# A change to a kernel

A Trainium2 kernel in Tile for eight cores. Each change is traced through the code before it is run; then its result is given, and at the end why.

## The inputs

From the reference program:

~~~python
D_MODEL = 1024
BATCH = 1
SEQ = 256
DEPTH = 2
CHUNK = 64
Q_BLOCK = 128
D_FF = 2816
NORM_EPS = 1e-6
A_HEADS = 4
A_QK_DIM = 64
A_V_DIM = 2 * A_QK_DIM
A_WIDTH = A_HEADS * A_V_DIM
A_COLS = 3 * A_WIDTH
B_HEAD_DIM = 64
B_WIDTH = D_MODEL - A_WIDTH
B_HEADS = B_WIDTH // B_HEAD_DIM
B_DECAY_RANK = 64
B_A_RANK = 64
B_GATE_RANK = 128
B_VRES_RANK = 32
B_LN_EPS = 64e-5
B_COLS = 3 * B_WIDTH + B_DECAY_RANK + B_A_RANK + B_GATE_RANK
B_SPLITS = [B_WIDTH, 2 * B_WIDTH, 3 * B_WIDTH, 3 * B_WIDTH + B_DECAY_RANK,
            3 * B_WIDTH + B_DECAY_RANK + B_A_RANK]
EVEN_IN = A_COLS + B_COLS
C_HEADS = 4
C_QK_DIM = D_MODEL // C_HEADS
C_V_DIM = 2 * C_QK_DIM
C_QK_WIDTH = C_HEADS * C_QK_DIM
C_V_WIDTH = C_HEADS * C_V_DIM
ODD_IN = 2 * C_QK_WIDTH + 2 * C_V_WIDTH
N_EVEN = (DEPTH + 1) // 2
N_ODD = DEPTH // 2
kernel_name = 'hybrid_diffattn_rwkv7_retention_macaron'
~~~

The reference program's inputs, by name, type and shape, before any split over the cores:

~~~text
x: bfloat16 [1, 256, 1024]
norms: bfloat16 [2, 6, 1024]
ffn_wgu: bfloat16 [2, 2, 1024, 5632]
ffn_wd: bfloat16 [2, 2, 2816, 1024]
even_w_in: bfloat16 [1, 1024, 3328]
even_w_out: bfloat16 [1, 1024, 1024]
diff_lam: bfloat16 [1, 4, 64]
diff_subln: bfloat16 [1, 128]
rwkv_mu: bfloat16 [1, 1792]
rwkv_vec: bfloat16 [1, 7, 512]
rwkv_w_up: bfloat16 [1, 64, 512]
rwkv_a_up: bfloat16 [1, 64, 512]
rwkv_g_up: bfloat16 [1, 128, 512]
rwkv_v0: bfloat16 [0, 512]
rwkv_v_down: bfloat16 [0, 512, 32]
rwkv_v_up: bfloat16 [0, 32, 512]
odd_w_in: bfloat16 [1, 1024, 6144]
odd_w_out: bfloat16 [1, 2048, 1024]
~~~

## The kernel

This version passes the check below. Parts that the changes do not touch are left out, as marked.

~~~python
import math
import numpy as np
import ml_dtypes
import concourse.bass as bass
import concourse.tile as tile
from concourse import mybir
BF = mybir.dt.bfloat16
F32 = mybir.dt.float32
I32 = mybir.dt.int32
A = mybir.AluOpType
AF = mybir.ActivationFunctionType
NR = 8
SEQ = 256
D = 1024
T = 128
KT = 8
# ... lines 17 to 19 left out
def input_shard_spec():
    ax = ("core_a", "core_b", "hbm")
    return {
        "ffn_wd": (None, None, ax, None),
        "odd_w_out": (None, ax, None),
        "rwkv_w_up": (None, None, ax),
        "rwkv_a_up": (None, None, ax),
        "rwkv_g_up": (None, None, ax),
        "rwkv_vec": (None, None, ax),
    }
def _shared_consts():
# ... lines 31 to 44 stand in the diff
    i = np.arange(SEQ, dtype=np.float64)
    dist = np.abs(i[:, None] - i[None, :])
    allowed = (i[None, :] // 64) <= (i[:, None] // 64)
    for c in range(NR):
# ... lines 49 to 54 left out
        dm = np.where(allowed, np.exp(math.log(g) * dist), 0.0) / 16.0
# ... lines 56 to 60 left out
class Conductor:
    def __init__(self, filler):
        self.streams, self.events, self.pe, self.filler = [], {}, 0.0, filler
    def add(self, gen, ready):
        self.streams.append([gen, ready, None])
    def run(self):
        self.streams += self.events.pop("stopped", [])
        while self.streams:
# ... lines 69 to 87 left out
            elif r[0] == "wait":
# ... lines 89 to 98 left out
class K:
    def __init__(self, tc, ins, outs):
        self.tc, self.nc, self.ins, self.outs = tc, tc.nc, ins, outs
    def wt(self, H, shape, dt, tag, bufs=1):
        return self.work.tile(shape, dt, tag=f"{tag}{H}", name=f"{tag}{H}", bufs=bufs)
    def pmm(self, H, dt=F32):
        return self.ps.tile([128, 512 if dt is F32 else 1024], dt, tag=f"mm{H}", name=f"mm{H}", bufs=2)
    def pst(self, H, dt=F32):
        return self.ps.tile([128, 512 if dt is F32 else 1024], dt, tag=f"st{H}", name=f"st{H}", bufs=1)
    def pat(self, H, dt=F32):
        return self.ps.tile([128, 512 if dt is F32 else 1024], dt, tag="at", name="at", bufs=1)
    def rsq(self, H, src, parts, n, scale, eps, tag):
        nc = self.nc
        ln = self.wt(H, [128, n], F32, tag + "l")[0:parts, :]
        out = self.wt(H, [128, n], F32, tag + "o")[0:parts, :]
        if eps is None:
            nc.scalar.activation(ln, src, AF.Ln, scale=scale)
        else:
            nc.scalar.activation(ln, src, AF.Ln, scale=scale, bias=eps[0:parts, :])
        nc.scalar.activation(out, ln, AF.Exp, scale=-0.5)
        return out
    def sigm(self, out, src, tmp, nbias=None, scale=-1.0):
        nc = self.nc
        if nbias is None:
            nc.scalar.activation(tmp, src, AF.Exp, scale=scale)
        else:
            nc.scalar.activation(tmp, src, AF.Exp, scale=scale, bias=nbias)
        n = tmp.shape[0]
        nc.scalar.activation(tmp, tmp, AF.Ln, bias=self.one1[0:n, :])
        nc.scalar.activation(out, tmp, AF.Exp, scale=-1.0)
    def wdma(self, out, in_):
        i = self.nc.sync.dma_start(out=out, in_=in_)
        if self.paced is not None:
            if len(self.paced) >= 3:
                self.tc.add_manual_dep(
                    i.ins, self.paced[-3].ins.name,
                    mybir.DependencyInfo(mybir.DependencyClass.Sync, mybir.DependencyReason.DATA),
                    reason="pace weight loads")
            self.paced.append(i)
    def load_all(self):
        nc, ins, W, C = self.nc, self.ins, self.wp, self.cp
# ... lines 140 to 146 stand in the diff
        nc.scalar.dma_start(out=sc[:, 0:512], in_=shared[:, 0:512])
        nc.scalar.dma_start(out=nrow[:], in_=ins["norms"].rearrange("l i (k p) -> (l i k) p", p=128))
        nc.scalar.dma_start(out=xa[1][:], in_=ins["x"][0, 128:256, :])
        pid = nc.sync.partition_id()
        h = pid // 2
        m = pid % 2
        self.wgu, self.wd = {}, {}
        self.paced = None
        def ffn_gu(l, i, split):
            wg = W.tile([128, KT, 2 * FF], BF, tag="wgu", name=f"wgu{l}{i}", bufs=2)
# ... lines 157 to 171 left out
        for H in range(2):
            self.wdma(out=xo[16 * H:16 * H + 16, :], in_=ins["x"][0, bass.ds(pid * 16 + 128 * H, 16), :])
        ffn_d(0, 0)
        prow = C.tile([32, 128], BF, name="prow")
# ... lines 176 to 194 stand in the diff
        self.wdma(out=pc[:], in_=percore[bass.ds(pid, 1), :, :].rearrange("o p c -> p (o c)"))
        self.biasA, self.biasB = pc[:, 0:128], pc[:, 128:384]
        self.dmask = [pc[:, 384:512], pc[:, 512:640]]
        lamr = C.tile([1, 256], BF, name="lamr")
# ... lines 199 to 217 stand in the diff
            s = src[0, :, 3072:3328] if off is None else src[0, :, bass.ds(off, n)]
            self.wdma(out=we[:, :, dst:dst + n], in_=s.rearrange("(k p) c -> p k c", p=128))
        self.we = we
        woe = W.tile([128, D], BF, name="woe")
        self.wdma(out=woe[0:64, :], in_=ins["even_w_out"][0, bass.ds(pid * 64, 64), :])
        self.wdma(out=woe[64:128, :], in_=ins["even_w_out"][0, bass.ds(512 + pid * 64, 64), :])
# ... lines 224 to 229 left out
        self.wdma(out=woo[:], in_=ins["odd_w_out"][0].rearrange("(j p) c -> p j c", p=128))
# ... lines 231 to 239 left out
    def prep_small(self):
        nc, C, W = self.nc, self.cp, self.work
# ... lines 242 to 248 left out
    def prep_x(self):
        nc, C = self.nc, self.cp
# ... lines 251 to 254 left out
        for H in range(2):
# ... lines 256 to 259 left out
            nc.scalar.activation(x2[:], x[:], AF.Square)
            self.x2.append(x2)
    def prep_even(self):
        nc, C, W = self.nc, self.cp, self.work
        pt = self.pat(1, BF)
# ... lines 265 to 282 stand in the diff
        nc.vector.tensor_mul(lp[:, 0, :], lr[:, 0, :], lr[:, 1, :])
        nc.vector.tensor_mul(lp[:, 1, :], lr[:, 2, :], lr[:, 3, :])
        ls = C.tile([1, 2], F32, name="ls")
        nc.vector.reduce_sum(ls[:], lp[:], axis=mybir.AxisListType.X)
        nc.scalar.activation(ls[:], ls[:], AF.Exp)
        lam = C.tile([1, 1], F32, name="lam")
        nc.vector.scalar_tensor_tensor(lam[:], ls[:, 1:2], -1.0, ls[:, 0:1], A.mult, A.add)
        nc.vector.tensor_scalar(lam[:], lam[:], -1.0, -0.2, A.mult, A.add)
        onef = C.tile([1, 128], F32, name="onef")
        nc.vector.memset(onef[:], 1.0)
        pl = self.pat(1)
        nc.tensor.matmul(pl[:, 0:1], lhsT=onef[:], rhs=lam[:], start=True, stop=True)
# ... lines 295 to 301 stand in the diff
        x = self.xin[H]
        sq = self.work.tile([128, D], BF, tag="junk", name="fsq")
        ss = self.wt(H, [128, 1], F32, "fss")
        nc.scalar.activation(sq[:], x[:], AF.Square, accum_out=ss[:])
        rs = self.rsq(H, ss[:], 128, 1, 1.0 / D, self.eps6, "fr")
# ... lines 307 to 322 left out
    def mmk(self, out, w, c0, n, h):
        for k in range(KT):
            self.nc.tensor.matmul(out, lhsT=w[:, k, c0:c0 + n], rhs=h(k), start=(k == 0), stop=(k == KT - 1))
    def out_proj(self, H, lhs_list, rhs_list, extra=None):
# ... lines 327 to 329 left out
        for hb in range(2):
            ps = self.pmm(H)
# ... lines 332 to 347 left out
    def exchange_rs(self, key, part, n=128):
        cc = self.cc
        land = self.lands[key]
        lv = land[:].rearrange("p (r f) -> p r f", r=NR)
        sem = self.sems.pop(0)
        inc = cc.remote_dma_broadcast_einops(lv, part[:], remote_sem=sem, rearrange="R p S f -> S p R f")
        cc.wait_inc(sem, inc, acquire=[land[:]])
        return lv
    def exchange_ag(self, key, src, n):
        cc = self.cc
        land = self.lands[key]
        lv = land[:].rearrange("p (r f) -> p r f", r=NR)
        sem = self.sems.pop(0)
        inc = cc.remote_dma_broadcast_einops(lv, src, remote_sem=sem, repeat="R p f -> S p R f")
        cc.wait_inc(sem, inc, acquire=[land[:]])
        return lv
    def reduce_norm(self, H, lv, gi, gnext, key, scale=None):
# ... lines 365 to 372 left out
        S = self.wt(H, [128, KT, 48], BF, "S48")
# ... lines 374 to 384 left out
        ps = self.pat(H)
# ... lines 386 to 390 left out
        rs = self.rsq(H, ps[:, 0:16], 128, 16, 1.0 / D, self.eps6, "r1")
# ... lines 392 to 405 left out
        xg = self.wt(H, [128, KT, 16], F32, "xg")
        gb2 = self.g[:, gnext[0], gnext[1], :].unsqueeze(2).to_broadcast([128, KT, 16])
        nc.vector.tensor_tensor(xg[:], x[:], gb2, A.mult)
        hs = self.wt(H, [128, KT, 16], BF, "hs")
        nc.vector.tensor_tensor(hs[:], xg[:], rs2.unsqueeze(1).to_broadcast([128, KT, 16]), A.mult)
# ... lines 411 to 417 stand in the diff
        yield (300, 2300 + 1700)
        return lambda k: hv[:, :, k, :]
    def ffn(self, l, i, h, H):
# ... lines 421 to 441 left out
        part = yield from self.out_proj(H, [wd[0:sz, j, :] for j, sz in enumerate(FSZ)],
                                        [act[0:sz, j, :] for j, sz in enumerate(FSZ)])
# ... lines 444 to 469 stand in the diff
        pscs = self.pat(H)
        for mp in range(2):
            psc = pscs[:, mp * 256:mp * 256 + 256]
            for kb in range(nk):
                nc.tensor.matmul(psc[:, kb * 128:(kb + 1) * 128], lhsT=qk[64 * mp:64 * mp + 64, 0, :],
                                 rhs=self.kT[kb][64 * mp:64 * mp + 64, :], start=True, stop=True)
            s = self.wt(H, [128, 256], F32, "s")[:, 0:nk * 128]
            nc.vector.scalar_tensor_tensor(s, psc[:, 0:nk * 128], 0.125, bias, A.mult, A.add)
# ... lines 478 to 484 stand in the diff
            rc = self.wt(H, [128, 1], F32, f"rc{mp}")
# ... lines 486 to 495 stand in the diff
        for kb in range(nk):
            nc.tensor.transpose(ptp[:, kb * 128:(kb + 1) * 128], p[:, kb * 128:(kb + 1) * 128], self.ident[:])
        pT = self.wt(H, [128, 256], BF, "pT")[:, 0:nk * 128]
        nc.scalar.copy(pT, ptp[:, 0:nk * 128])
        yield (64 * nk, 600)
# ... lines 501 to 504 left out
        sq = self.wt(H, [128, 128], BF, "asq")
# ... lines 506 to 509 left out
        rs = self.rsq(H, ss[:], 128, 1, 1.0 / 128, self.eps6, "ar")
        dg = self.wt(H, [128, 128], BF, "dg")
        nc.vector.tensor_scalar(dg[:], self.ident[:], rs, None, A.mult)
        yield (64 * nk, 2000)
        pr = self.pat(H)
        nc.tensor.matmul(pr[0:64, 0:128], lhsT=oa[:], rhs=dg[:], start=True, stop=True)
# ... lines 516 to 750 stand in the diff
        qk = E.tile([128, 4, T], BF, name=f"oqk{H}")
        ps = self.pmm(H)
        for c in range(4):
            self.mmk(ps[:, c * 128:(c + 1) * 128], wo, c * 128, 128, h)
# ... lines 755 to 769 left out
        sg = self.wt(H, [128, 256], F32, "e0")
        self.sigm(sg[:], psg[:, 0:256], sg[:])
        nc.vector.tensor_tensor(sg[:], sg[:], psg[:, 0:256], A.mult)
        nk = H + 1
        if H == 1:
            yield ("wait", "oqk0")
# ... lines 776 to 785 left out
        py = self.pmm(H)
# ... lines 787 to 790 left out
        sq = self.wt(H, [128, 2, T], BF, "pT")
        nc.scalar.activation(sq[:].rearrange("p a t -> p (a t)"), py[:, 0:256], AF.Square)
        yield (128 * nk, 500)
        pq = self.pst(H)
# ... lines 795 to 801 left out
        lv = self.exchange_rs(("r", 1, 1, H), part, 144)
        yield (512, 2500)
        return lv
    def odd_scale(self, H):
        def go(lv):
# ... lines 807 to 815 left out
            rs = self.rsq(H, sp[:].rearrange("p h t -> p (h t)"), 128, 64, 1.0 / 512, self.eps6, "or")
# ... lines 817 to 829 left out
    def finish(self, H):
        nc, W = self.nc, self.work
# ... lines 832 to 839 left out
        lv = self.exchange_ag(("a", 1, 2, H), o[:], 128)
        dst = self.outs[0][0, H * 128:(H + 1) * 128, :].rearrange("(r t) (k d) -> (t k) r d", t=16, k=KT)
        (nc.sync if H == 0 else nc.scalar).dma_start(out=dst, in_=lv)
    def run(self):
        from contextlib import ExitStack
        tc, nc = self.tc, self.nc
        with ExitStack() as st:
# ... lines 847 to 855 left out
            for l in range(2):
                for s in range(3):
                    for H in range(2):
                        n = NR * (144 if (l == 1 and s == 1) else 128)
                        self.lands["r", l, s, H] = self.lp.tile([128, n], BF, name=f"lr{l}{s}{H}")
                    for H in range(2):
# ... lines 862 to 867 stand in the diff
                self.sems = list(cc.sems)
                cst = self.cp.tile([128, 3], F32, name="cst")
                for i, val in enumerate((1.0, 1e-6, 64e-5)):
                    nc.vector.memset(cst[:, i:i + 1], val)
                self.one1, self.eps6, self.eps5 = (cst[:, i:i + 1] for i in range(3))
# ... lines 873 to 875 left out
                self.mixT = [self.ep.tile([128, T], BF, name=f"mix{H}") for H in range(2)]
                cond = Conductor(self.keep_warm)
                self.dummy = self.ps.tile([128, 512], F32, tag="dm", name="dm", bufs=1)
                cond.add(self.main(0), 4500)
                cond.add(self.main(1), 7000)
                with tc.manual_schedule(engines=MANUAL):
                    cond.run()
# ... lines 883 to 895 stand in the diff
        return lv
    def keep_warm(self, gap):
        for _ in range(int(gap * FILL / 230)):
            self.nc.tensor.matmul(self.dummy[:], lhsT=self.ident, rhs=self.sc[:, 0:512], start=True, stop=True)
    def main(self, H):
        h = yield from self.first_h(H)
        for l in range(2):
# ... lines 903 to 912 stand in the diff
            else:
                lv = yield from self.odd(H, h)
            h = yield from self.reduce_norm(H, lv, (l, 3), (l, 4), (l, 1), self.odd_scale(H) if l else None)
            lv = yield from self.ffn(l, 1, h, H)
            h = yield from self.reduce_norm(H, lv, (l, 5), (1, 0) if l == 0 else None, (l, 2))
# ... lines 918 to 920 left out
~~~

## The check

Each version is built for the chip and then run in the instruction-level simulator with its race detector on. The run must end, and the outputs must be finite and agree with the reference within bounds. A version can fail by a data race, a semaphore race, a deadlock, NaN or inf, wrong values, a read of memory that it has not written, or a refusal by the build. The simulator fills memory that was never written with NaN and refuses most reads of bytes that still belong to an earlier tile. Tile gives a tile its slot at its first write; tiles of one tag take their slots in the order in which the code first writes them, while other ready work may be reordered; a deadlock over slots is found when the kernel is built.

## Change 1, to the kernel above

~~~diff
--- before.py
+++ after.py
@@ -31,14 +31,14 @@
     p = np.arange(128)
     ident = np.eye(128, dtype=np.float32)
     ones = np.ones((128, 128), np.float32)
-    cent = np.zeros((128, 64), np.float32)
-    cent[:64] = np.eye(64) - 1.0 / 64
+    blk64 = (p[:, None] // 64 == p[None, :] // 64).astype(np.float32)
+    cent = ident - blk64 / 64
     strict_u = (p[:, None] < p[None, :]).astype(np.float32)
     incl_u = (p[:, None] <= p[None, :]).astype(np.float32)
     strict_l = strict_u.T
     blk16 = (p[:, None] // 16 == p[None, :] // 16).astype(np.float32)
     parts = [ident, ones, cent, strict_u, incl_u, strict_l, strict_u * blk16, strict_l * blk16]
-    parts.append(strict_l * (1 - blk16))
+    parts += [strict_l * (1 - blk16), blk64]
     return np.concatenate(parts, axis=1).astype(ml_dtypes.bfloat16)
 def _core_consts():
     out = np.zeros((NR, 128, 640), np.float32)
@@ -140,7 +140,7 @@
         shared = nc.inline_tensor(_shared_consts(), name="shared_consts")
         percore = nc.inline_tensor(_core_consts(), name="core_consts")
         xa = [self.work.tile([128, D], BF, tag="big", name=f"xin{H}", bufs=4) for H in range(2)]
-        sc = C.tile([128, 1088], BF, name="sc")
+        sc = C.tile([128, 1280], BF, name="sc")
         nrow = C.tile([96, 128], BF, name="nrow")
         xo = C.tile([32, D], BF, name="xo")
         nc.sync.dma_start(out=xa[0][:], in_=ins["x"][0, 0:128, :])
@@ -176,19 +176,18 @@
         nc.gpsimd.memset(prow[:], 0.0)
         mu = ins["rwkv_mu"]
         q = nc.sync
-        self.wdma(out=prow[0:1, 0:64], in_=mu[0:1, bass.ds(pid * 64, 64)])
-        self.wdma(out=prow[0:1, 64:128], in_=mu[0:1, bass.ds(512 + pid * 64, 64)])
-        self.wdma(out=prow[1:2, 0:64], in_=mu[0:1, bass.ds(1024 + pid * 64, 64)])
-        self.wdma(out=prow[1:2, 64:128], in_=mu[0:1, 1536:1600])
-        self.wdma(out=prow[2:3, 0:64], in_=mu[0:1, 1600:1664])
-        self.wdma(out=prow[3:4, :], in_=mu[0:1, 1664:1792])
-        self.wdma(out=prow[4:11, 0:64], in_=ins["rwkv_vec"][0, :, :])
-        self.wdma(out=prow[11:12, 0:64], in_=ins["diff_subln"][0:1, bass.ds(m * 64, 64)])
-        wup = C.tile([128, 64], BF, name="wup")
-        aup = C.tile([64, 64], BF, name="aup")
+        two = lambda ap, n: ap.unsqueeze(1).to_broadcast([n, 2, 64])
+        for i in range(3):
+            self.wdma(out=prow[i:i + 1, :].rearrange("o (a c) -> o a c", a=2),
+                      in_=two(mu[0:1, bass.ds(512 * i + pid * 64, 64)], 1))
+        self.wdma(out=prow[3:5, :], in_=mu[0:1, 1536:1792].rearrange("o (a c) -> (o a) c", a=2))
+        self.wdma(out=prow[5:12, :].rearrange("o (a c) -> o a c", a=2), in_=two(ins["rwkv_vec"][0, :, :], 7))
+        self.wdma(out=prow[12:13, 0:64], in_=ins["diff_subln"][0:1, bass.ds(m * 64, 64)])
+        wup = C.tile([64, 64], BF, name="wup")
+        aup = C.tile([128, 64], BF, name="aup")
         gup = C.tile([128, 64], BF, name="gup")
-        self.wdma(out=wup[64:128, :], in_=ins["rwkv_w_up"][0])
-        self.wdma(out=aup[:], in_=ins["rwkv_a_up"][0])
+        self.wdma(out=wup[:], in_=ins["rwkv_w_up"][0])
+        self.wdma(out=aup[64:128, :], in_=ins["rwkv_a_up"][0])
         self.wdma(out=gup[:], in_=ins["rwkv_g_up"][0])
         self.wup, self.aup, self.gup = wup, aup, gup
         pc = C.tile([128, 640], F32, name="pc")
@@ -199,19 +198,18 @@
         self.wdma(out=lamr[:], in_=ins["diff_lam"][0].rearrange("(o a) b -> o (a b)", o=1))
         self.nrow, self.prow, self.lamr = nrow, prow, lamr
         self.paced = []
-        self.wdma(out=sc[:, 512:1088], in_=shared[:, 512:1088])
+        self.wdma(out=sc[:, 512:1280], in_=shared[:, 512:1280])
         self.xin, self.xo, self.sc = xa, xo, sc
         self.ident = sc[:, 0:128]
         self.ones = sc[:, 128:256]
-        self.cent = sc[0:64, 256:320]
-        self.su_iu = sc[:, 320:576]
-        self.sl = sc[:, 576:704]
-        self.su_sl16 = sc[:, 704:960]
-        self.sl16 = sc[:, 832:960]
-        self.off16 = sc[:, 960:1088]
+        self.cent = sc[:, 256:384]
+        self.su_iu = sc[:, 384:640]
+        self.su_sl16 = sc[:, 768:1024]
+        self.off16 = sc[:, 1024:1152]
+        self.blk64 = sc[:, 1152:1280]
         we = W.tile([128, KT, 1024], BF, tag="win", name="we")
         src = ins["even_w_in"]
-        cols = [(384, 1536 + pid * 64, 64), (448, 2048 + pid * 64, 64), (512, 2560 + pid * 64, 64), (576, None, 256),
+        cols = [(576, None, 256), (448, 2048 + pid * 64, 64), (384, 1536 + pid * 64, 64), (512, 2560 + pid * 64, 64),
                 (0, h * 128, 128), (128, 512 + h * 128, 128), (256, 1024 + pid * 64, 64),
                 (320, 1024 + h * 128 + (1 - m) * 64, 64)]
         for dst, off, n in cols:
@@ -265,18 +263,18 @@
         nc.tensor.transpose(pt[:, 0:32], self.prow[:], self.ident[0:32, 0:32])
         pv = C.tile([128, 32], F32, name="pv")
         nc.vector.tensor_copy(pv[:], pt[:, 0:32])
-        one_m = C.tile([128, 4], F32, name="one_m")
-        nc.vector.tensor_scalar(one_m[:], pv[:, 0:4], -1.0, 1.0, A.mult, A.add)
+        one_m = C.tile([128, 5], F32, name="one_m")
+        nc.vector.tensor_scalar(one_m[:], pv[:, 0:5], -1.0, 1.0, A.mult, A.add)
         self.mu, self.one_m = pv, one_m
-        v = lambda i: pv[0:64, 4 + i:5 + i]
-        hw = C.tile([64, 4], F32, name="hw")
+        v = lambda i: pv[:, 5 + i:6 + i]
+        hw = C.tile([128, 4], F32, name="hw")
         nc.vector.tensor_scalar(hw[:, 0:1], v(0), -1.0, None, A.mult)
         nc.vector.tensor_scalar(hw[:, 1:2], v(1), -1.0, None, A.mult)
         nc.vector.tensor_scalar(hw[:, 2:3], v(3), -1.0, 1.0, A.mult, A.add)
         self.w0n, self.a0n, self.kaq = (hw[:, i:i + 1] for i in range(3))
         self.kk_g, self.ka, self.rk_g, self.lnw, self.lnb = v(2), v(3), v(4), v(5), v(6)
         sl = C.tile([64, 1], F32, name="sl")
-        nc.vector.tensor_scalar(sl[:], pv[0:64, 11:12], 0.8, None, A.mult)
+        nc.vector.tensor_scalar(sl[:], pv[0:64, 12:13], 0.8, None, A.mult)
         self.subln = sl[:]
         lp = C.tile([1, 2, 64], F32, name="lp")
         lr = self.lamr[:].rearrange("o (a b) -> o a b", a=4)
@@ -295,7 +293,7 @@
         nlam = C.tile([128, 1], F32, name="nlam")
         nc.vector.tensor_copy(nlam[:], pl[:, 0:1])
         self.nlam = nlam[:]
-        self.zerof = C.tile([64, 128], F32, name="zerof")
+        self.zerof = C.tile([128, 128], F32, name="zerof")
         nc.vector.memset(self.zerof[:], 0.0)
     def first_h(self, H):
         nc = self.nc
@@ -411,7 +409,11 @@
         nc.scalar.activation(self.x2[H][:], x[:], AF.Square)
         lv = self.exchange_ag(("a",) + key + (H,), hs[:].rearrange("p k t -> p (k t)"), 128)
         hv = lv.rearrange("p r (k t) -> p r k t", k=KT)
-        if gnext[1] == 2:
+        if gnext == (0, 2):
+            nc.vector.tensor_copy(self.hcj[:, :, 1 + H * 128:129 + H * 128].rearrange("p k (r t) -> p k r t", r=NR),
+                                  lv.rearrange("p r (k t) -> p k r t", k=KT))
+            self.hc[H] = lambda k: self.hcj[:, k, 1 + H * 128:129 + H * 128]
+        elif gnext[1] == 2:
             hc = self.work.tile([128, KT, NR, 16], BF, tag="big", name="hc", bufs=4)
             nc.vector.tensor_copy(hc[:], lv.rearrange("p r (k t) -> p k r t", k=KT))
             self.hc[H] = lambda k: hc[:, k, :, :].rearrange("p r t -> p (r t)")
@@ -444,26 +446,27 @@
         lv = self.exchange_rs(("r", l, 2 * i, H), part)
         yield (770, 2300)
         return lv
-    def even_a(self, H, h):
-        nc, W, E = self.nc, self.work, self.ep
-        if H == 1:
-            yield ("wait", ("A", 0))
-        we = self.we
+    def a_proj(self, H, h):
+        nc, E, we = self.nc, self.ep, self.we
         qk = E.tile([128, 2, T], BF, name=f"qk{H}")
-        ps = self.pat(H)
+        v = E.tile([128, 128], BF, name=f"va{H}")
+        ps = self.pst(0) if H == 0 else self.pat(H)
         self.mmk(ps[:, 0:128], we, 0, 128, h)
+        yield (520, 0)
         self.mmk(ps[:, 128:256], we, 128, 128, h)
+        yield (520, 0)
         for k in range(KT):
             nc.tensor.matmul(ps[:, 256:384], lhsT=self.hc[H](k), rhs=we[:, k, 256:384], start=(k == 0), stop=(k == KT - 1))
         nc.scalar.copy(qk[:].rearrange("p a t -> p (a t)"), ps[:, 0:256])
-        v = E.tile([128, 128], BF, name=f"va{H}")
         nc.scalar.copy(v[:], ps[:, 256:384])
-        self.kT[H], self.vA[H] = qk[:, 1, :], v
-        yield (1600, 500)
-        if H == 0:
-            yield ("set", "qk0", 0)
-        else:
-            pass
+        self.qA[H], self.kT[H], self.vA[H] = qk, qk[:, 1, :], v
+        yield (520, 500)
+    def a_core(self, H):
+        nc = self.nc
+        if H == 1:
+            yield ("wait", ("A", 0))
+            yield from self.a_proj(1, self.hh[1])
+        qk = self.qA[H]
         nk = H + 1
         bias = self.biasA if H == 0 else self.biasB
         es, cs = [], []
@@ -478,7 +481,7 @@
             mx = self.wt(H, [128, 1], F32, "mx")
             nc.vector.reduce_max(mx[:], s, axis=mybir.AxisListType.X)
             nmx = self.wt(H, [128, 1], F32, "nmx")
-            nc.vector.tensor_scalar(nmx[:], mx[:], -1.0, None, A.mult)
+            nc.gpsimd.tensor_scalar(nmx[:], mx[:], -1.0, None, A.mult)
             e = self.wt(H, [128, 256], F32, f"e{mp}")[:, 0:nk * 128]
             sm = self.wt(H, [128, 1], F32, f"sm{mp}")
             nc.scalar.activation(e, s, AF.Exp, bias=nmx[:], accum_out=sm[:])
@@ -486,10 +489,10 @@
             nc.vector.reciprocal(rc[:], sm[:])
             es.append(e)
             cs.append(rc)
-        yield (64 * 2 * nk, 4000)
-        nc.vector.tensor_scalar(cs[1][:], cs[1][:], self.nlam, None, A.mult)
+        yield (64 * 2 * nk, 3000)
+        nc.gpsimd.tensor_scalar(cs[1][:], cs[1][:], self.nlam, None, A.mult)
         t = self.wt(H, [128, 256], F32, "s")[:, 0:nk * 128]
-        nc.vector.tensor_scalar(t, es[1], cs[1][:], None, A.mult)
+        nc.gpsimd.tensor_scalar(t, es[1], cs[1][:], None, A.mult)
         p = self.wt(H, [128, 256], BF, "pp")[:, 0:nk * 128]
         nc.vector.scalar_tensor_tensor(p, es[0], cs[0][:], t, A.mult, A.add)
         ptp = self.pat(H, BF)
@@ -516,235 +519,257 @@
         nc.vector.tensor_scalar(self.mixT[H][0:64, :], pr[0:64, 0:128], self.subln, None, A.mult)
         yield (64, 300)
         yield ("set", ("A", H), 0)
-    def even_b(self, H, h):
+    ZT = {"wa": (576, 128), "k": (448, 64), "r": (384, 64), "v": (512, 64), "g": (704, 128)}
+    def zproj(self, H, t, h):
+        z = self.z[t]
+        c0, n = self.ZT[t]
+        if n == 128:
+            if H == 0:
+                self.mmk(z[:, 0:129], self.we, c0, n, lambda k: self.hcj[:, k, 0:129])
+            else:
+                self.mmk(z[:, 129:257], self.we, c0, n, h)
+        else:
+            self.mmk(z[64 * H:64 * H + 64, 0:129], self.we, c0, n, lambda k: self.hcj[:, k, 128 * H:128 * H + 129])
+    def even_first(self, h):
+        self.z = {"wa": self.pmm(0), "k": self.pmm(0)}
+        rv = self.pmm(1)
+        self.z["r"], self.z["v"] = rv[:, 0:129], rv[:, 256:385]
+        self.z["g"] = self.pmm(1)
+        yield from self.a_proj(0, h)
+        for t in ("wa", "k", "r", "v", "g"):
+            self.zproj(0, t, h)
+            yield (530, 0)
+    def shifted(self, t, i, n, out):
+        nc, z = self.nc, self.z[t]
+        za = self.wt("J", [128, n], F32, f"za{n}", 2)
+        nc.scalar.mul(za[:], z[:, 1:n + 1], self.one_m[:, i:i + 1])
+        nc.vector.scalar_tensor_tensor(out[:], z[:, 0:n], self.mu[:, i:i + 1], za[:], A.mult, A.add)
+        return out
+    def even_b(self):
         nc, E = self.nc, self.ep
-        we = self.we
         ct = EXPH
-        zt = {}
-        if H == 0:
-            self.zprev = {}
-        else:
-            yield ("wait", "z0")
-        tiles = ((384, 128), (512, 128), (640, 64), (704, 128))
-        f32 = lambda tag: self.wt(H, [64, T], F32, tag)
-        def zproj(t):
-            c0, n = tiles[t]
-            ps = self.pmm(H)
-            self.mmk(ps[0:n, 0:128], we, c0, n, h)
-            zb = E.tile([128, 1 + T], F32, name=f"zb{H}{t}")
-            if H == 0:
-                nc.vector.memset(zb[:, 0:1], 0.0)
-                self.zprev[t] = zb
-            else:
-                nc.vector.tensor_copy(zb[0:n, 0:1], self.zprev[t][0:n, T:T + 1])
-            nc.scalar.copy(zb[0:n, 1:T + 1], ps[0:n, 0:128])
-            za = self.wt(H, [128, T], F32, "za", 4)
-            nc.scalar.mul(za[0:n, :], ps[0:n, 0:128], self.one_m[0:n, t:t + 1])
-            zt[t] = (zb, za)
-        def shift(t, p0, p1, out):
-            zb, za = zt[t]
-            nc.vector.scalar_tensor_tensor(out, zb[p0:p1, 0:T], self.mu[p0:p1, t:t + 1], za[p0:p1, :], A.mult, A.add)
-            return out
-        zproj(1)
-        xw = self.wt(H, [128, T], F32, "xw")
-        shift(1, 64, 128, xw[64:128, :])
-        tw = self.wt(H, [128, T], BF, "tw")
-        self.sigm(xw[64:128, :], xw[64:128, :], xw[64:128, :], scale=-2.0)
-        nc.vector.tensor_scalar(tw[64:128, :], xw[64:128, :], 2.0, -1.0, A.mult, A.add)
+        h = self.hh[1]
+        jt = lambda tag, dt=F32, n=T, bufs=1: self.wt("J", [128, n], dt, tag, bufs)
+        halves = ((0, slice(0, 64)), (1, slice(64, 128)))
+        self.zproj(1, "wa", h)
+        xs = self.shifted("wa", 3, 256, jt("xs", BF, 256))
+        tf = jt("tf", F32, 256)
+        tw = jt("tw", BF, 256)
+        self.sigm(tf[0:64, :], xs[0:64, :], tf[0:64, :], scale=-2.0)
+        nc.vector.tensor_scalar(tw[0:64, :], tf[0:64, :], 2.0, -1.0, A.mult, A.add)
         yield (520, 0)
-        zproj(2)
-        xa = self.wt(H, [64, T], BF, "xa")
-        shift(2, 0, 64, xa[:])
+        self.zproj(1, "k", h)
+        k = self.shifted("k", 1, T, jt("k"))
+        sq = jt("ksq", BF)
+        nc.scalar.activation(sq[:], k[:], AF.Square, scale=self.kk_g)
         yield (520, 0)
-        zproj(0)
-        k = shift(0, 64, 128, E.tile([64, T], F32, name=f"k{H}")[:])
-        kkr = f32("kkr")
-        nc.vector.tensor_scalar(kkr[:], k, self.kk_g, None, A.mult)
-        sq = self.wt(H, [64, T], BF, "ksq")
-        nc.scalar.activation(sq[:], kkr[:], AF.Square)
-        r = shift(0, 0, 64, E.tile([64, T], F32, name=f"r{H}")[:])
-        yield (520, 300)
-        pu = self.pst(H)
-        nc.tensor.matmul(pu[0:64, 0:128], lhsT=self.wup[64:128, :], rhs=tw[64:128, :], start=True, stop=True)
-        th = f32("wth")
-        pkk = self.pmm(H)
-        nc.tensor.matmul(pkk[0:64, 128:256], lhsT=self.aup[:], rhs=xa[:], start=True, stop=True)
-        nc.tensor.matmul(pkk[0:64, 0:128], lhsT=self.ones[0:64, 0:64], rhs=sq[:], start=True, stop=True)
-        self.sigm(th[:], pu[0:64, 0:128], th[:], nbias=self.w0n)
-        S = E.tile([64, 1 + T], F32, name=f"S{H}")
-        nc.vector.memset(S[:, 0:1], 0.0)
+        self.zproj(1, "r", h)
+        yield (520, 0)
+        self.zproj(1, "v", h)
+        r = self.shifted("r", 0, T, jt("r"))
+        v = self.shifted("v", 2, T, jt("v"))
+        yield (520, 0)
+        pu = self.pmm(0)
+        for H, hs in halves:
+            nc.tensor.matmul(pu[hs, 0:128], lhsT=self.wup[:], rhs=tw[0:64, H * 128:H * 128 + 128], start=True, stop=True)
+        pa = self.pst(1)
+        for H, hs in halves:
+            nc.tensor.matmul(pa[hs, 0:128], lhsT=self.aup[64:128, :], rhs=xs[64:128, H * 128:H * 128 + 128],
+                             start=True, stop=True)
+        nc.tensor.matmul(pa[:, 128:256], lhsT=self.blk64, rhs=sq[:], start=True, stop=True)
+        th = jt("th")
+        self.sigm(th[:], pu[:, 0:128], th[:], nbias=self.w0n)
+        S = jt("S", F32, 1 + T)
+        nc.gpsimd.memset(S[:, 0:1], 0.0)
         nc.vector.tensor_tensor_scan(S[:, 1:T + 1], th[:], self.zerof[:], 0.0, A.add, A.add)
-        bm = E.tile([64, 2], F32, name=f"bm{H}")
+        bm = jt("bm", F32, 2)
         nc.vector.tensor_scalar(bm[:, 0:1], S[:, 64:65], ct, None, A.mult)
         nc.vector.tensor_scalar(bm[:, 1:2], S[:, 64:65], -ct, None, A.mult)
-        av = f32("av")
-        self.sigm(av[:], pkk[0:64, 128:256], av[:], nbias=self.a0n)
-        ep = E.tile([64, 1 + T], F32, name=f"ep{H}")
+        rm = jt("rm")
+        nc.vector.tensor_scalar(rm[:], pa[:, 128:256], 1e-24, None, A.max)
+        rn = self.rsq("J", rm[:], 128, T, 1.0, None, "rn")
+        av = jt("av")
+        self.sigm(av[:], pa[:, 0:128], av[:], nbias=self.a0n)
+        ep = jt("ep", F32, 1 + T)
         nc.scalar.activation(ep[:], S[:], AF.Exp, bias=bm[:, 0:1], scale=-ct)
-        en = f32("en")
+        en = jt("en")
         nc.scalar.activation(en[:], S[:, 1:T + 1], AF.Exp, bias=bm[:, 1:2], scale=ct)
-        kf = f32("kf")
-        nc.vector.tensor_scalar(kf[:], av[:], self.ka, self.kaq, A.mult, A.add)
-        rm = f32("rm")
-        nc.vector.tensor_scalar(rm[:], pkk[0:64, 0:128], 1e-24, None, A.max)
-        rn = self.rsq(H, rm[:], 64, T, 1.0, None, "rn")
-        yield (200, 0)
-        zproj(3)
-        yield (520, 0)
-        if H == 0:
-            yield ("set", "z0", 0)
-        v = shift(1, 0, 64, E.tile([64, T], F32, name=f"v{H}")[:])
-        vb = self.wt(H, [64, T], BF, "vb")
-        nc.vector.tensor_copy(vb[:], v)
-        kk = f32("kk")
-        nc.vector.tensor_mul(kk[:], kkr[:], rn)
-        ar = E.tile([64, 2, T], BF, name=f"ar{H}")
-        bk = E.tile([64, 2, T], BF, name=f"bk{H}")
-        b = f32("b")
+        kk = jt("kk")
+        nc.vector.scalar_tensor_tensor(kk[:], k[:], self.kk_g, rn, A.mult, A.mult)
+        b = jt("b")
         nc.vector.tensor_mul(b[:], kk[:], av[:])
-        nc.vector.tensor_mul(ar[:, 0, :], kk[:], ep[:, 0:T])
-        nc.vector.tensor_mul(bk[:, 0, :], b[:], en[:])
-        nc.vector.tensor_mul(ar[:, 1, :], r, ep[:, 1:T + 1])
-        kp = f32("kp")
-        nc.vector.tensor_mul(kp[:], k, kf[:])
-        nc.vector.tensor_mul(bk[:, 1, :], kp[:], en[:])
-        yield (1, 3200)
-        arf = ar[:].rearrange("p a t -> p (a t)")
-        ps1 = self.pmm(H)
-        nc.tensor.matmul(ps1[:, 0:256], lhsT=bk[:, 0, :], rhs=arf, start=True, stop=True)
-        nc.tensor.matmul(ps1[:, 256:384], lhsT=ar[:, 0, :], rhs=bk[:, 0, :], start=True, stop=True)
-        UT = self.wt(H, [128, 2, 128], BF, "UT", 2)
-        nc.vector.tensor_mul(UT[:, 0, :], ps1[:, 0:128], self.su_sl16[:, 0:128])
-        nc.vector.tensor_mul(UT[:, 1, :], ps1[:, 256:384], self.sl16[:])
-        ps2 = self.pmm(H)
-        nc.tensor.matmul(ps2[:, 0:256], lhsT=bk[:, 1, :], rhs=arf, start=True, stop=True)
-        NM = self.wt(H, [128, 128], BF, "NM", 2)
-        UR = E.tile([128, 128], BF, name=f"UR{H}")
-        To = self.wt(H, [128, 128], BF, "To")
-        AR = E.tile([128, 256], BF, name=f"AR{H}")
-        vc = E.tile([128, 64], BF, name=f"vc{H}")
-        nw = 64 * (H + 1)
-        yield (330, 600)
+        ar = jt("ar", BF, 256)
+        bk = jt("bk", BF, 256)
+        nc.vector.tensor_mul(ar[:, 0:128], kk[:], ep[:, 0:T])
+        nc.vector.tensor_mul(bk[:, 0:128], b[:], en[:])
+        nc.vector.tensor_mul(ar[:, 128:256], r[:], ep[:, 1:T + 1])
+        kf = jt("kf")
+        nc.gpsimd.tensor_scalar(kf[:], av[:], self.ka, self.kaq, A.mult, A.add)
+        kp = jt("kp")
+        nc.gpsimd.tensor_mul(kp[:], k[:], kf[:])
+        nc.vector.tensor_mul(bk[:, 128:256], kp[:], en[:])
+        rk = jt("rk", BF)
+        rr = jt("rr")
+        nc.gpsimd.tensor_scalar(rr[:], r[:], self.rk_g, None, A.mult)
+        nc.gpsimd.tensor_mul(rk[:], rr[:], kp[:])
+        vb = jt("vb", BF)
+        nc.gpsimd.tensor_copy(vb[:], v[:])
+        yield (300, 0)
+        self.zproj(1, "g", h)
+        xg = self.shifted("g", 4, 256, jt("xg", F32, 256))
+        yield (520, 3000)
+        ps1, ps2 = [self.pmm(0), self.pmm(1)], [None, None]
+        UT = jt("UT", BF, 512, 2)
+        for H, hs in halves:
+            nc.tensor.matmul(ps1[H][:, 0:256], lhsT=bk[hs, 0:128], rhs=ar[hs, :], start=True, stop=True)
+            nc.tensor.matmul(ps1[H][:, 256:384], lhsT=ar[hs, 0:128], rhs=bk[hs, 0:128], start=True, stop=True)
+        quad = lambda t: t.rearrange("p (h a t) -> p h a t", h=2, a=2)
+        m16 = self.su_sl16.rearrange("p (a t) -> p a t", a=2)
+        for H in range(2):
+            nc.vector.tensor_tensor(quad(UT[:])[:, H], ps1[H][:].rearrange("p (a t) -> p a t", a=4)[:, 0:4:2, :], m16, A.mult)
+        for H, hs in halves:
+            ps2[H] = self.pmm(H)
+            nc.tensor.matmul(ps2[H][:, 0:256], lhsT=bk[hs, 128:256], rhs=ar[hs, :], start=True, stop=True)
+        NM = jt("NM", BF, 256, 2)
+        To, UR = jt("To", BF, 256), jt("UR", BF, 256)
+        AR = jt("AR", BF, 512)
+        vc = jt("vc", BF)
+        X = jt("X", BF, 192)
+        sg = jt("sg", BF, 256)
+        hh = lambda t, H, n=128: t[:, H * n:(H + 1) * n]
+        ib = self.ident.unsqueeze(1).to_broadcast([128, 2, 128])
+        two = lambda t: t.rearrange("p (h t) -> p h t", h=2)
+        yield (300, 700)
         for step in range(3):
-            U, Tt = UT[:, 0, :], UT[:, 1, :]
-            pq = self.pmm(H)
-            nc.tensor.matmul(pq[:, 0:128], lhsT=Tt, rhs=U, start=True, stop=True)
-            nc.tensor.matmul(pq[:, 128:256], lhsT=U, rhs=Tt, start=True, stop=True)
+            U = lambda H: UT[:, H * 256:H * 256 + 128]
+            Tt = lambda H: UT[:, H * 256 + 128:H * 256 + 256]
+            pq = [self.pst(0), self.pst(1)]
+            for H in range(2):
+                nc.tensor.matmul(pq[H][:, 0:128], lhsT=Tt(H), rhs=U(H), start=True, stop=True)
+                nc.tensor.matmul(pq[H][:, 128:256], lhsT=U(H), rhs=Tt(H), start=True, stop=True)
             if step == 0:
-                nc.vector.tensor_tensor(NM[:], self.ident, U, A.subtract)
-                nc.vector.tensor_mul(To[:], ps1[:, 256:384], self.off16)
-                nc.vector.tensor_mul(UR[:], ps1[:, 128:256], self.su_iu[:, 128:256])
-                nc.vector.tensor_mul(AR[:], ps2[:, 0:256], self.su_iu[:])
-            UT = self.wt(H, [128, 2, 128], BF, "UT", 2)
-            nc.scalar.copy(UT[:].rearrange("p a t -> p (a t)"), pq[:, 0:256])
-            yield (128, 500)
-            pn = self.pst(H)
-            nc.tensor.matmul(pn[:, 0:128], lhsT=UT[:, 1, :], rhs=NM[:], start=True, stop=True)
-            if step == 0:
-                nc.tensor.matmul(pn[:, 128:192], lhsT=vb[:], rhs=self.cent, start=True, stop=True)
-            NM2 = self.wt(H, [128, 128], BF, "NM", 2)
-            nc.vector.tensor_tensor(NM2[:], pn[:, 0:128], NM[:], A.add)
+                nc.vector.tensor_tensor(two(NM[:]), ib, quad(UT[:])[:, :, 0, :], A.subtract)
+                for H in range(2):
+                    nc.vector.tensor_mul(hh(AR, H, 256), ps2[H][:, 0:256], self.su_iu)
+                for H in range(2):
+                    nc.vector.tensor_mul(hh(To, H), ps1[H][:, 256:384], self.off16)
+                for H in range(2):
+                    nc.vector.tensor_mul(hh(UR, H), ps1[H][:, 128:256], self.su_iu[:, 128:256])
+            UT = jt("UT", BF, 512, 2)
+            for H in range(2):
+                nc.scalar.copy(hh(UT, H, 256), pq[H][:, 0:256])
+            yield (260, 600)
+            pn = self.ps.tile([128, 512], F32, tag="dm", name="pn", bufs=1)
+            for H in range(2):
+                nc.tensor.matmul(hh(pn, H), lhsT=UT[:, H * 256 + 128:H * 256 + 256], rhs=hh(NM, H), start=True, stop=True)
+            NM2 = jt("NM", BF, 256, 2)
+            nc.vector.tensor_tensor(NM2[:], pn[:, 0:256], NM[:], A.add)
             NM = NM2
             if step == 0:
-                nc.scalar.copy(vc[:], pn[:, 128:192])
-                rk = self.wt(H, [64, T], BF, "rk")
-                nc.vector.scalar_tensor_tensor(rk[:], r, self.rk_g, kp[:], A.mult, A.mult)
+                pvc = self.pmm(0)
+                nc.tensor.matmul(pvc[:, 0:128], lhsT=vb[:], rhs=self.cent, start=True, stop=True)
+                nc.scalar.copy(vc[:], pvc[:, 0:128])
             elif step == 1:
-                px = self.pmm(H)
-                nc.tensor.matmul(px[:, 0:64], lhsT=AR[:, 0:128], rhs=vc[:], start=True, stop=True)
-                if H == 1:
-                    nc.tensor.matmul(px[:, 64:128], lhsT=ar[:, 0, :], rhs=self.ident[0:64, 0:64], start=True, stop=True)
-                X = self.wt(H, [128, nw], BF, "X")
-                nc.vector.tensor_copy(X[:], px[:, 0:nw])
-        yield (64, 350)
-        pp = self.pmm(H)
-        nc.tensor.matmul(pp[:, 0:128], lhsT=To[:], rhs=NM[:], start=True, stop=True)
-        nc.tensor.matmul(pp[:, 128:256], lhsT=NM[:], rhs=To[:], start=True, stop=True)
-        P = self.wt(H, [128, 2, 128], BF, "UT", 2)
-        nc.scalar.copy(P[:].rearrange("p a t -> p (a t)"), pp[:, 0:256])
-        py1 = self.pst(H)
-        nc.tensor.matmul(py1[:, 0:nw], lhsT=NM[:], rhs=X[:], start=True, stop=True)
-        y = self.wt(H, [128, nw], BF, "ys", 2)
-        nc.vector.tensor_copy(y[:], py1[:, 0:nw])
-        yield (190, 450)
+                px = self.pmm(1)
+                for H in range(2):
+                    nc.tensor.matmul(px[:, H * 64:H * 64 + 64], lhsT=AR[:, H * 256:H * 256 + 128], rhs=vc[:, H * 64:H * 64 + 64],
+                                     start=True, stop=True)
+                nc.tensor.matmul(px[:, 128:192], lhsT=ar[64:128, 0:128], rhs=self.ident[64:128, 64:128], start=True, stop=True)
+                nc.vector.tensor_copy(X[:], px[:, 0:192])
+        yield (130, 400)
+        cols = (slice(0, 64), slice(64, 192))
+        def evac(P, pp, n):
+            for H in range(2):
+                nc.scalar.copy(P[:, H * 256:H * 256 + n], pp[H][:, 0:n])
+        pp = [self.pst(0), self.pst(1)]
+        for H in range(2):
+            nc.tensor.matmul(pp[H][:, 0:128], lhsT=hh(To, H), rhs=hh(NM, H), start=True, stop=True)
+            nc.tensor.matmul(pp[H][:, 128:256], lhsT=hh(NM, H), rhs=hh(To, H), start=True, stop=True)
+        P = jt("UT", BF, 512, 2)
+        evac(P, pp, 256)
+        py1 = self.pmm(0)
+        for H in range(2):
+            nc.tensor.matmul(py1[:, cols[H]], lhsT=hh(NM, H), rhs=X[:, cols[H]], start=True, stop=True)
+        y = jt("ys", BF, 192, 2)
+        nc.vector.tensor_copy(y[:], py1[:, 0:192])
+        yield (400, 500)
         for lev in range(3):
-            p2 = None
             if lev < 2:
-                p2 = self.pmm(H)
-                nc.tensor.matmul(p2[:, 0:128], lhsT=P[:, 1, :], rhs=P[:, 0, :], start=True, stop=True)
-                if lev == 0:
-                    nc.tensor.matmul(p2[:, 128:256], lhsT=P[:, 0, :], rhs=P[:, 1, :], start=True, stop=True)
-            pyl = self.pst(H)
-            nc.tensor.matmul(pyl[:, 0:nw], lhsT=P[:, 0, :], rhs=y[:], start=True, stop=True)
+                p2 = [self.pst(0), self.pst(1)]
+                for H in range(2):
+                    P0, P1 = P[:, H * 256:H * 256 + 128], P[:, H * 256 + 128:H * 256 + 256]
+                    nc.tensor.matmul(p2[H][:, 0:128], lhsT=P1, rhs=P0, start=True, stop=True)
+                    if lev == 0:
+                        nc.tensor.matmul(p2[H][:, 128:256], lhsT=P0, rhs=P1, start=True, stop=True)
+            pyl = self.pmm(0)
+            for H in range(2):
+                nc.tensor.matmul(pyl[:, cols[H]], lhsT=P[:, H * 256:H * 256 + 128], rhs=y[:, cols[H]], start=True, stop=True)
             if lev < 2:
-                P = self.wt(H, [128, 2, 128], BF, "UT", 2)
-                n = 256 if lev == 0 else 128
-                nc.scalar.copy(P[:].rearrange("p a t -> p (a t)")[:, 0:n], p2[:, 0:n])
-            y2 = self.wt(H, [128, nw], BF, "ys", 2)
+                P = jt("UT", BF, 512, 2)
+                evac(P, p2, 256 if lev == 0 else 128)
+            y2 = jt("ys", BF, 192, 2)
             if lev == 0:
-                nc.vector.tensor_tensor(y2[:], y[:], pyl[:, 0:nw], A.subtract)
+                nc.vector.tensor_tensor(y2[:], y[:], pyl[:, 0:192], A.subtract)
             elif lev == 1:
-                nc.vector.tensor_tensor(y2[:], y[:], pyl[:, 0:nw], A.add)
+                nc.vector.tensor_tensor(y2[:], y[:], pyl[:, 0:192], A.add)
             else:
-                nc.vector.scalar_tensor_tensor(y2[:], pyl[:, 0:nw], -1.0, y[:], A.mult, A.subtract)
+                nc.vector.scalar_tensor_tensor(y2[:], pyl[:, 0:192], -1.0, y[:], A.mult, A.subtract)
             y = y2
-            yield (190 if lev < 2 else 64, 400)
+            yield (400 if lev < 2 else 130, 400)
             if lev == 0:
-                pb = self.pst(H)
-                nc.tensor.matmul(pb[0:64, 0:128], lhsT=self.ones[0:64, 0:64], rhs=rk[:], start=True, stop=True)
-                bonus = E.tile([64, T], F32, name=f"bonus{H}")
-                nc.vector.tensor_mul(bonus[:], pb[0:64, 0:128], v)
-                xg = self.wt(H, [128, T], F32, "xgg")
-                zb, za = zt[3]
-                nc.vector.scalar_tensor_tensor(xg[:], zb[:, 0:T], self.mu[:, 3:4], za[:], A.mult, A.add)
-                sg = self.wt(H, [128, T], BF, "sg")
+                pb = self.pmm(1)
+                nc.tensor.matmul(pb[:, 0:128], lhsT=self.blk64, rhs=rk[:], start=True, stop=True)
+                bonus = jt("bonus")
+                nc.vector.tensor_mul(bonus[:], pb[:, 0:128], v[:])
                 self.sigm(sg[:], xg[:], xg[:])
-        SA = y[:, 0:64]
-        if H == 1:
-            pq = self.pmm(H)
-            nc.tensor.matmul(pq[0:64, 0:128], lhsT=y[:, 64:128], rhs=UR[:], start=True, stop=True)
-            Q = self.wt(H, [64, 128], BF, "Q")
-            nc.vector.tensor_tensor(Q[:], pq[0:64, 0:128], ar[:, 1, :], A.add)
-            yield (64, 350)
-            yield ("wait", "Sf")
-            el = self.wt(H, [64, 1], F32, "el")
-            nc.scalar.activation(el[:], bm[:, 1:2], AF.Exp)
-            S0 = E.tile([64, 64], BF, name="S0")
-            nc.vector.tensor_scalar(S0[:], self.Sf[:], el[:], None, A.mult)
-        py = self.pmm(H)
-        nc.tensor.matmul(py[0:64, 0:128], lhsT=vc[:], rhs=AR[:, 128:256], start=True, stop=False)
-        nc.tensor.matmul(py[0:64, 0:128], lhsT=SA, rhs=UR[:], start=False, stop=(H == 0))
-        if H == 1:
-            nc.tensor.matmul(py[0:64, 0:128], lhsT=S0[:], rhs=Q[:], start=False, stop=True)
-        sqy = self.wt(H, [64, T], BF, "sqy")
-        nc.scalar.activation(sqy[:], py[0:64, 0:128], AF.Square)
-        yield (128, 450)
-        pv = self.pst(H)
-        nc.tensor.matmul(pv[0:64, 0:128], lhsT=self.ones[0:64, 0:64], rhs=sqy[:], start=True, stop=True)
-        nc.tensor.matmul(pv[0:64, 128:256], lhsT=self.gup[:], rhs=sg[:], start=True, stop=True)
-        rs = self.rsq(H, pv[0:64, 0:128], 64, T, 1.0 / 64, self.eps5, "rv")
-        yn = f32("yn")
-        nc.vector.tensor_tensor(yn[:], py[0:64, 0:128], rs, A.mult)
-        nc.vector.tensor_scalar(yn[:], yn[:], self.lnw, self.lnb, A.mult, A.add)
-        nc.vector.tensor_add(yn[:], yn[:], bonus[:])
-        nc.vector.tensor_tensor(self.mixT[H][64:128, :], yn[:], pv[0:64, 128:256], A.mult)
-        yield (128, 1700)
-        yield ("set", ("B", H), 0)
-        if H == 0:
-            ptb = self.pmm(H, BF)
-            nc.tensor.transpose(ptb[:, 0:64], bk[:, 0, :], self.ident[0:64, 0:64])
-            nc.tensor.transpose(ptb[:, 64:128], bk[:, 1, :], self.ident[0:64, 0:64])
-            bkt = self.wt(H, [128, 128], BF, "bkt")
-            nc.vector.tensor_copy(bkt[:], ptb[:, 0:128])
-            yield (64, 400)
-            pst = self.pmm(H)
-            nc.tensor.matmul(pst[0:64, 0:64], lhsT=bkt[:, 64:128], rhs=vc[:], start=True, stop=False)
-            nc.tensor.matmul(pst[0:64, 0:64], lhsT=bkt[:, 0:64], rhs=SA, start=False, stop=True)
-            Sf = E.tile([64, 64], F32, name="Sf")
-            nc.vector.tensor_scalar(Sf[:], pst[0:64, 0:64], ep[:, T:T + 1], None, A.mult)
-            self.Sf = Sf
-            yield (64, 300)
-            yield ("set", "Sf", 0)
+                ptb = self.pmm(1, BF)
+                nc.tensor.transpose(ptb[:, 0:64], bk[0:64, 0:128], self.ident[0:64, 0:64])
+                nc.tensor.transpose(ptb[:, 64:128], bk[0:64, 128:256], self.ident[0:64, 0:64])
+                bkt = jt("bkt", BF)
+                nc.vector.tensor_copy(bkt[:], ptb[:, 0:128])
+                el = jt("el", F32, 2)
+                nc.scalar.activation(el[:, 0:1], bm[:, 1:2], AF.Exp)
+                nc.gpsimd.tensor_copy(el[64:128, 1:2], ep[0:64, T:T + 1])
+                nc.gpsimd.tensor_mul(el[64:128, 0:1], el[64:128, 0:1], el[64:128, 1:2])
+                nc.gpsimd.tensor_scalar(bonus[:], bonus[:], self.lnb, None, A.add)
+                yield (200, 0)
+            elif lev == 1:
+                pg = self.ps.tile([128, 512], F32, tag="dm", name="pg", bufs=1)
+                for H, hs in halves:
+                    nc.tensor.matmul(pg[hs, 0:128], lhsT=self.gup[:], rhs=sg[:, H * 128:H * 128 + 128], start=True, stop=True)
+                g = jt("gate")
+                nc.scalar.copy(g[:], pg[:, 0:128])
+                nc.gpsimd.tensor_mul(bonus[:], bonus[:], g[:])
+                yield (130, 0)
+        pst = self.pmm(1)
+        nc.tensor.matmul(pst[64:128, 0:64], lhsT=bkt[:, 64:128], rhs=vc[:, 0:64], start=True, stop=False)
+        nc.tensor.matmul(pst[64:128, 0:64], lhsT=bkt[:, 0:64], rhs=y[:, 0:64], start=False, stop=True)
+        pQ = self.pst(0)
+        nc.tensor.matmul(pQ[64:128, 0:128], lhsT=y[:, 128:192], rhs=hh(UR, 1), start=True, stop=True)
+        S0 = jt("S0", BF, 64)
+        nc.vector.tensor_scalar(S0[64:128, :], pst[64:128, 0:64], el[64:128, 0:1], None, A.mult)
+        Q = jt("Q", BF)
+        nc.vector.tensor_tensor(Q[64:128, :], pQ[64:128, 0:128], ar[64:128, 128:256], A.add)
+        py = self.pmm(0)
+        for H, hs in halves:
+            nc.tensor.matmul(py[hs, 0:128], lhsT=vc[:, H * 64:H * 64 + 64], rhs=AR[:, H * 256 + 128:H * 256 + 256],
+                             start=True, stop=False)
+            nc.tensor.matmul(py[hs, 0:128], lhsT=y[:, H * 64:H * 64 + 64], rhs=hh(UR, H), start=False, stop=(H == 0))
+        yield (500, 500)
+        nc.tensor.matmul(py[64:128, 0:128], lhsT=S0[64:128, :], rhs=Q[64:128, :], start=False, stop=True)
+        sqy = jt("sqy", BF)
+        nc.scalar.activation(sqy[:], py[:, 0:128], AF.Square)
+        yg = jt("yg")
+        nc.vector.scalar_tensor_tensor(yg[:], py[:, 0:128], self.lnw, g[:], A.mult, A.mult)
+        yield (64, 450)
+        pv = self.pst(1)
+        nc.tensor.matmul(pv[:, 0:128], lhsT=self.blk64, rhs=sqy[:], start=True, stop=True)
+        rs = self.rsq("J", pv[:, 0:128], 128, T, 1.0 / 64, self.eps5, "rv")
+        nc.vector.tensor_tensor(yg[:], yg[:], rs, A.mult)
+        for H, hs in halves:
+            nc.vector.tensor_tensor(self.mixT[H][64:128, :], yg[hs, :], bonus[hs, :], A.add)
+        yield (64, 1500)
+        yield ("set", "B", 0)
     def odd(self, H, h):
         nc, W, E = self.nc, self.work, self.ep
         wo = self.wo
@@ -862,6 +887,9 @@
                         self.lands["a", l, s, H] = self.lp.tile([128, NR * 128], BF, name=f"la{l}{s}{H}")
             outs = [t[:] for t in self.lands.values()]
             self.hc = {}
+            self.qA, self.hh = {}, {}
+            self.hcj = self.ep.tile([128, KT, 257], BF, name="hcj")
+            nc.gpsimd.memset(self.hcj[:, :, 0:1], 0.0)
             self.kT, self.vA, self.okT, self.ov = {}, {}, {}, {}
             with tc.collective(replica_groups=[list(range(8))], shared_outs=outs, sems=24) as cc:
                 self.cc = cc
@@ -883,13 +911,16 @@
                 cond.filler = lambda gap: None
                 cond.run()
                 cond.filler = self.keep_warm
+                self.dummy = self.ps.tile([128, 512], F32, tag="dm", name="dm2", bufs=1)
                 with tc.manual_schedule(engines=MANUAL):
                     cond.run()
     def mixer_even(self, H, h):
-        yield ("spawn", self.even_b(H, h))
-        yield ("spawn", self.even_a(H, h))
+        if H == 0:
+            yield ("spawn", self.a_core(0))
+            yield ("spawn", self.even_b())
+            yield ("spawn", self.a_core(1))
         yield ("wait", ("A", H))
-        yield ("wait", ("B", H))
+        yield ("wait", "B")
         part = yield from self.out_proj(H, [self.woe], [self.mixT[H][:]])
         lv = self.exchange_rs(("r", 0, 1, H), part)
         yield (256, 2300)
@@ -903,10 +934,12 @@
             lv = yield from self.ffn(l, 0, h, H)
             if l == 0 and H == 0:
                 self.prep_x()
+                self.prep_even()
             h = yield from self.reduce_norm(H, lv, (l, 1), (l, 2), (l, 0))
             if l == 0:
+                self.hh[H] = h
                 if H == 0:
-                    self.prep_even()
+                    yield from self.even_first(h)
                 yield ("stop",)
                 lv = yield from self.mixer_even(H, h)
                 yield ("stop",)
~~~

### Trace

1. The diff, in order.
- Constants: `cent` becomes [128,128] block-diagonal, `blk64` is appended; `sc` grows from 1088 to 1280 columns.
- `prow` is reordered: rows 0-2 are r/k/v mu written twice, 3-4 wa and g mu, 5-11 the vectors written twice, 12 subln. `wup` moves to partitions 0-63, `aup` to 64-127.
- The views of `sc` and the order of the `we` loads change.
- `prep_even`: `one_m` has 5 columns, `hw` and `zerof` 128 partitions.
- `reduce_norm`: for `(0, 2)` the gathered h goes to the joint `hcj`.
- `even_a` becomes `a_proj` and `a_core`; three small operations move to GpSimd.
- `even_b` treats both halves at once, on partitions 0-63 and 64-127; tags mm0, mm1, st0, st1 and dm are shared.
- `run` and `main`: `hcj`, `hh`, a new dm tile, `prep_even` earlier, `even_first` before the stop, one event "B".

2. Constants. Ten parts of 128 make 1280 columns: ident 0, ones 128, cent 256, strict_u 384, incl_u 512, strict_l 640, strict_u·blk16 768, strict_l·blk16 896, off-block 1024, blk64 1152. `su_iu = sc[:, 384:640]`, `su_sl16 = sc[:, 768:1024]`, `off16 = sc[:, 1024:1152]` and `blk64 = sc[:, 1152:1280]` agree. The DMAs cover 0:512 and 512:1280. The printed uses of `self.sl16` go with the old `even_b`; `self.sl` has no printed use.

3. Parameters. For i=0,1,2 the source is `512 * i + pid * 64`, that is r, k, v. Row 3 is mu 1536:1664 (w, then a), row 4 is 1664:1792 (g). `shifted` is called with r→0, k→1, v→2, wa→3, g→4. `v(i) = pv[:, 5 + i]` meets rows 5-11, and subln reads `pv[0:64, 12:13]`. The DMA broadcast repeats only a source, which the Trainium skill's DMA page allows. In `we`, 576:640 is w and 640:704 is a, so w lands on partitions 0-63 with `wup`, and a on 64-127 with `aup`.

4. The token shift. Column 0 of `hcj` is zeroed; half H fills 1+128H to 128+128H. For "wa", H=0 gives z columns 0:129 and H=1 gives 129:257; `z[:, 0:256]` is then the previous token of `z[:, 1:257]`. For "k", the upper half reads `hcj` 128:257, whose first column is token 127. Are the H=1 columns written when read? `hh[1]` is set after `reduce_norm` of H=1, and `even_b` is spawned only after both streams have stopped. Every column read has a writer.

5. PSUM slots: mm0 2, mm1 2, st0, st1, at, dm, eight banks. After `even_first`, mm0 holds wa and k, and mm1 holds rv and g.
- `pu` takes wa's bank after `shifted("wa")`; `ps1` takes k's and rv's, read earlier in the code.
- `ps2` takes pu's bank (read by the `th` sigmoid) and g's (read by `xg`).
- `pvc` needs a free mm0 slot; the last readers of ps2[0] (AR) and of ps1[0] (To and UR) are emitted earlier in step 0. `px` at step 1 needs a free mm1 slot; ps1[1] and ps2[1] are both read by then.
- `py1` needs a free mm0 slot; ps1[0] and ps2[0] are read in step 0, and `pvc` is copied into vc there. The `pyl` tiles alternate after their reads.
- `pa` on st1 is read by `rm` and `av` before `pq` needs st1. Each later st0/st1 pair is evacuated before the next pair.
- `pn` and `pg` on dm follow the dummy, which nobody reads; the filler is off in this run, and `dm2` replaces the dummy for the next.
No cycle shows inside `even_b`.

6. Could z, holding both mm1 banks, starve `main(1)`'s FFN, on which `even_b` depends? That needs `main(1)` to ask for `pmm(1)` after z["r"] and z["g"] are first written. `main(0)` starts at 4500 and `main(1)` at 7000. Behind its FFN, `main(0)` pays the printed exchange delays 2300 and 4000, then `a_proj` (three times 520), wa and k (530 each) before r. The lag of 2500 is far smaller, so `main(1)`'s out_proj should be emitted first. Its `reduce_norm` uses `at`, and `a_proj(0)` uses st0 instead. The Conductor's selection code is left out, so this is an estimate; a hang remains possible, not shown.

7. Bits and groups. z["r"] and z["v"] share a bank; v's start clears bits over its quadrants, but r's group of that half has ended. `py` opens a group on partitions 0-63 and another on 64-127: different quadrants, which the Trainium skill's PSUM page calls independent. The last `S0` matmul adds in 64-127 before anything else starts there.

8. Row tiles. `ps1[0]` and `ps2[0]` use rows 0-63, `ps1[1]` and `ps2[1]` rows 64-127, in separate banks. `pa`, `px` and `py` mix 64-row and 128-row matmuls in one bank; the rows overlap, so these are not two distinct row tiles of one mode, the case warned of. Operand pairs share a start: `aup[64:128]` with `xs[64:128]`, `S0[64:128]` with `Q[64:128]`, `ar[64:128]` with `ident[64:128, 64:128]`.

9. Values. `ps1` blocks 0 and 2, taken by `[:, 0:4:2, :]`, are columns 0:128 and 256:384, both written. `U` and `Tt` bind UT late, but are called before UT is reassigned. X columns are SA0 0:64, SA1 64:128, carry 128:192; `cols[1]` covers the last two under half 1's matrix. `el` on 64-127 is exp(bm1) of half 1 times `ep[0:64, T]` of half 0, equal to the old `Sf` and `S0` scaling. The output (py·lnw·rs)·g + (bonus+lnb)·g equals the old formula. `xs` rounds w to bf16 before the sigmoid, a small loss since `tw` was already bf16.

10. Engines. The new GpSimd operands `mx`, `cs`, `es`, `av`, `k`, `r`, `v`, `bonus`, `g`, `ep` are all in SBUF; `g` is copied out of `pg` by ScalarE first. Is `tensor_copy(el[64:128, 1:2], ep[0:64, T:T + 1])` legal, moving partitions? The Trainium skill does not forbid a different output start; it warns that consecutive Pool instructions do not order the cores. The multiply that follows reads the bytes just written, a dependency Tile tracks. VectorE's two-SBUF-input operations start in equal quadrants, the final `yg[hs, :]` with `bonus[hs, :]` included; the half-range ones that write `S0` and `Q` take one input from PSUM.

11. Events and pools. "B" has two waiters, as ("A", 0) had before (a second-half wait and the mixer). `a_core(1)` waits for ("A", 0), which `a_core(0)` sets. `prep_even` moves ahead of `reduce_norm`; its DMAs `prow` and `lamr` precede the paced weights and wait on no later PE work. UT, NM and ys keep two buffers, each read before its slot recurs. SBUF falls: one set of J tiles replaces two sets of H tiles, against 4112 bytes for `hcj`.

12. Weighing: no certain fault was found. Riskiest are the mm1 banks held across the stop, which the 2500 lag against over 6000 of delays makes safe, and the partition-moving GpSimd copy, whose reader Tile orders. The forecast is a pass, with deadlock as the likeliest alternative.

Verdict before the run: it passes the check (chance of passing: 73 in 100).

### Result

The version passed the check.

## Why change 1 passed

A near version deadlocked:

~~~text
concourse.bass_interp.DeadlockException: Deadlock detected!
Tile pn_985 (needed by I-986, InstMatmult from kernel.py::664) is waiting for a slot of tag 'dm' of pool 'ps' (bufs=1); all of that tag's slots are held by dm_260.
Tile UTJ_1045 (needed by I-1046, InstTensorCopy from kernel.py::660) is waiting for a slot of tag 'UTJ' (without tag= or offset=, a tile's tag is its name) of pool 'work' (bufs=2); all of that tag's slots are held by UTJ_972, UTJ_999.
Tile wgu11_239 (needed by I-240, InstDMACopy from kernel.py::130) is waiting for a slot of tag 'wgu' of pool 'w' (bufs=2); all of that tag's slots are held by wgu01_206, wgu10_219.
[cut]
~~~

From that version to this one:

~~~diff
--- before.py
+++ after.py
@@ -912,4 +912,5 @@
                 cond.run()
                 cond.filler = self.keep_warm
+                self.dummy = self.ps.tile([128, 512], F32, tag="dm", name="dm2", bufs=1)
                 with tc.manual_schedule(engines=MANUAL):
                     cond.run()
~~~

Tag `dm` of pool `ps` has `bufs=1`. Before the mixer it belongs to `self.dummy`, the tile that `keep_warm` writes. The changed `even_b` first writes `pn` and then `pg` in that tag, during the `cond.run()` whose filler is `lambda gap: None`. Afterwards `cond.filler = self.keep_warm` is restored and the third `cond.run()` can issue filler matmuls again.

The line that keeps this right is `self.dummy = self.ps.tile([128, 512], F32, tag="dm", name="dm2", bufs=1)`. Later filler then writes a new tile, first written after `pn` and `pg`, so the old dummy's last access lies before them and its slot can be released.

The near version lacks only that line. Its later filler still writes the first dummy, so that tile's release depends on accessors that come after `pn` in the code. The message says so: `pn_985` waits for `dm`, "all of that tag's slots are held by dm_260". The `UTJ` and `wgu` waits are listed alongside it; likely they are knock-on effects, since the mixer cannot pass `pn`.

The deciding rule is that a tile's release depends on all of its accessors, and the message bears it out.

The trace in hindsight. The forecast was right. Step 5 decided it: it named `dm2` as replacing the dummy for the next run, but did not say that without it the old dummy would be held past `pn`; step 12 ranked other places as riskiest.

Step 5's "alternate after their reads" holds: the `pyl` tiles alternate between mm0's two slots, while in that phase mm1 serves `pb`, `ptb` and `pst`. Step 11's two earlier waiters of ("A", 0) are right as well: the old `even_a` of the second half and the mixer of the first.

Step 6 rested on the left-out Conductor code; the pass settles that no slot deadlock arose there. The pass also settles that the simulator accepts the partition-moving GpSimd copy; the chip is not run.

To carry over. When a tile of a one-slot tag is used again after other tiles of that tag are written in between, check that the later use goes to a newly allocated tile, since the old one is released only after its last accessor.
